# A change to a kernel

A Trainium2 kernel in raw Bass. Each change is traced through the code before it is run; then its result is given, and at the end why.

## The inputs

From the reference program:

~~~python
D_MODEL = 1024
BATCH = 1
SEQ = 512
DEPTH = 1
DEC_BATCH = 8
DEC_SEQ = 8
PAST_LEN = 2048
PAGE_SIZE = 128
D_INNER = 2 * D_MODEL
SSD_HEAD_DIM = 64
SSD_HEADS = D_INNER // SSD_HEAD_DIM
SSD_GROUPS = 8
SSD_STATE = 128
SSD_CONV = 4
SSD_CHUNK = 128
CONV_DIM = D_INNER + 2 * SSD_GROUPS * SSD_STATE
ATT_HEADS = 16
ATT_HEAD_DIM = 64
KV_HEADS = 4
GQA_REP = ATT_HEADS // KV_HEADS
ATT_WIDTH = ATT_HEADS * ATT_HEAD_DIM
KV_WIDTH = KV_HEADS * ATT_HEAD_DIM
MOBA_BLOCK = 256
MOBA_TOPK = 3
Q_BLOCK = 128
ROT_DIM = ATT_HEAD_DIM // 4
ROPE_THETA = 500000.0
MEM_TOKENS = 256
MEM_HEADS = 4
MEM_HEAD_DIM = 256
MEM_WIDTH = MEM_HEADS * MEM_HEAD_DIM
D_FF = 2816
FFN_CONV = 3
N_BRANCH = 3
RMS_EPS = 1e-6
NEG_INF = -1e30
IN_SPLITS = (D_INNER, CONV_DIM, SSD_HEADS, ATT_WIDTH, KV_WIDTH, KV_WIDTH, MEM_WIDTH, N_BRANCH * D_MODEL)
D_IN_PROJ = D_INNER + CONV_DIM + SSD_HEADS + ATT_WIDTH + 2 * KV_WIDTH + MEM_WIDTH + N_BRANCH * D_MODEL
~~~

The reference program's inputs, by name, type and shape:

~~~text
x_prompt: float32 [1, 512, 1024]
x_sample: float32 [8, 8, 1024]
cache_k: float32 [1, 160, 128, 4, 64]
cache_v: float32 [1, 160, 128, 4, 64]
cache_mem_k: float32 [1, 8, 256, 4, 256]
cache_mem_v: float32 [1, 8, 256, 4, 256]
state_ssm: float32 [1, 8, 32, 64, 128]
state_conv: float32 [1, 8, 3, 4096]
state_ffn_conv: float32 [1, 8, 2, 5632]
page_table: int32 [8, 16]
mem_prompt: float32 [1, 256, 1024]
norm1_w: float32 [1, 1024]
w_in: float32 [1, 1024, 11808]
ssd_conv_w: float32 [1, 4, 4096]
ssd_conv_b: float32 [1, 4096]
dt_bias: float32 [1, 32]
a_log: float32 [1, 32]
d_skip: float32 [1, 32]
ssd_norm_w: float32 [1, 2048]
mem_norm_w: float32 [1, 1024]
w_mem_kv: float32 [1, 1024, 2048]
w_ssd_out: float32 [1, 2048, 1024]
w_attn_out: float32 [1, 1024, 1024]
w_mem_out: float32 [1, 1024, 1024]
w_o: float32 [1, 1024, 1024]
norm2_w: float32 [1, 1024]
w_up: float32 [1, 1024, 5632]
ffn_conv_w: float32 [1, 3, 5632]
ffn_conv_b: float32 [1, 5632]
w_down: float32 [1, 2816, 1024]
final_norm_w: float32 [1024]
~~~

## The kernel

This version passes the check below. Parts that the changes do not touch are left out, as marked.

~~~python
from collections import namedtuple
from contextlib import ExitStack
import numpy as np
import concourse.bass as bass
from concourse import mybir
F32 = mybir.dt.float32
F32R = mybir.dt.float32r
ALU = mybir.AluOpType
ACT = mybir.ActivationFunctionType
AX = mybir.AxisListType.X
P = 128
D = 1024
KT = D // P
SEQ = 512
NB, DT = 8, 8
TS = NB * DT
T = SEQ + TS
HALF = T // 2
CH = SEQ // P
HEADS = 32
GROUPS = 8
GH = HEADS // GROUPS
SCONV, FCONV = 4, 3
# ... lines 24 to 33 left out
PAST, PAGE = 2048, 128
NPG = PAST // PAGE
MEM = 256
EPS = 1e-6
NEG = -1e30
def offsets(parts):
    at, out = 0, {}
# ... lines 41 to 44 left out
CST, CST_W = offsets([
# ... lines 46 to 48 left out
CST_A = CST["rot"][0]
FEA, FEA_W = offsets([
# ... lines 51 to 67 left out
FFN_PIECES = (8, 8, 6)
class Chain:
    def __init__(self, eng, sem):
        self.e, self.sem, self.base, self.i, self.per, self.local = eng, sem, 0, None, 0, 0
# ... lines 72 to 79 left out
        self.base, self.local, self.i, self.per = self.base + self.local, 0, i, per
# ... lines 81 to 84 left out
def build_program(nc, io):
    ctx = ExitStack()
    with ctx:
        def sb(name, shape, dt=F32):
            return ctx.enter_context(nc.sbuf_tensor(name, shape, dt))
        def stage_sb(stack, name, shape, dt=F32):
            return stack.enter_context(nc.sbuf_tensor(name, shape, dt))
        def sem(name):
            return ctx.enter_context(nc.semaphore(name))
        cst = sb("cst", [P, CST_A])
        fea = sb("fea", [P, FEA_W])
        xn_hi, xn_lo = sb("xn_hi", [P, KT, T], F32R), sb("xn_lo", [P, KT, T], F32R)
        y_hi, y_lo = sb("y_hi", [P, KT, T], F32R), sb("y_lo", [P, KT, T], F32R)
        merged = sb("merged", [P, KT, T])
# ... lines 99 to 106 left out
        def c_(name, p=P):
            at, w = CST[name]
            return cst[0:p, at:at + w] if at < CST_A else cst_b[0:p, at - CST_A:at - CST_A + w]
# ... lines 110 to 112 left out
        ident, ones = c_("ident"), c_("ones")
        dps = ctx.enter_context(nc.psum_tensor("dps", [P, 2, 2, 512], F32))
        psA = ctx.enter_context(nc.psum_tensor("psA", [P, 512], F32))
        psLE = ctx.enter_context(nc.psum_tensor("psLE", [P, 2, 512], F32))
        psL, psE = psLE[:, 0, :], psLE[:, 1, :]
        psY = ctx.enter_context(nc.psum_tensor("psY", [P, 512], F32))
# ... lines 119 to 121 left out
        dense_full = [sem("dense_full0"), sem("dense_full1")]
        dense_free = [sem("dense_free0"), sem("dense_free1")]
# ... lines 124 to 129 left out
        def stage_end(e, own):
            ended[own] += 1
            count = ended[own]
            e.drain().then_inc(stage_done[own], 1)
            for other in range(3):
                e.wait_ge(stage_done[other], count)
        def from_one(count):
            return count + 1
        def two(ap):
            return ap.rearrange("p (h c) -> p h c", h=2)
        def slot(n0, u, i=0, nb=0):
            return (n0 + u) % 2, (n0 + u) // 2 + i * (nb // 2)
        def pe_dense(pe, tile, hi, lo, nk=KT, width=T, ready=None, part=None):
            par, k0 = tile
            first, end = part or (0, nk)
            if first == 0:
                pe.wait_ge(w_split[par], from_one(k0 + 1))
                pe.wait_ge(dense_free[par], k0)
            spans = [(0, 0, width)] if width <= 512 and width != T else [(0, 0, HALF), (1, HALF, HALF)]
            for k in range(first, end):
                if ready:
                    pe.wait_ge(ready[0], ready[1] + k)
                wh, wl = w_hi[:, par, k * P:(k + 1) * P], w_lo[:, par, k * P:(k + 1) * P]
                for j, (w, a) in enumerate(((wh, hi), (wh, lo), (wl, hi))):
                    for b, c0, cw in spans:
                        mm = pe.matmul(dps[:, par, b, 0:cw], w, a[:, k, c0:c0 + cw],
                                       start=(k == 0 and j == 0), stop=(k == nk - 1 and j == 2))
            if end == nk:
                mm.then_inc(dense_full[par], 1)
        nstream = [0]
        def take(count):
            n = nstream[0]
            nstream[0] += count
            return n
# ... lines 164 to 166 left out
        def norm_stage(name, src, wname, hi, lo, width=T, ready={}, plain=None, summed=None, meanwhile=None):
# ... lines 168 to 290 left out
        def cols(ap2, off, w=1):
            return ap2[:, bass.ds(off, w)]
# ... lines 293 to 724 left out
        dt_e, dt_l, dt_t, dt_f = (sem(f"dt_{k}") for k in ("exp", "ln", "tr", "full"))
# ... lines 726 to 844 left out
        def merge_stage(name):
            st = ExitStack()
            gth = stage_sb(st, f"{name}_gth", [P, 2, T])
            tmp = stage_sb(st, f"{name}_tmp", [P, 2, T])
            st.close()
            n0 = take(2 * KT)
            before = merges[0] * KT
            merges[0] += 1
            def pe_f(pe):
                with pe.Fori(0, KT // 2) as i:
                    for u in range(4):
                        gate = u % 2 == 0
                        pe_dense(pe, slot(n0, u, i, 4), xn_hi if gate else y_hi, xn_lo if gate else y_lo)
            def act_f(act):
                with act.Fori(0, KT // 2) as i:
                    for u in (0, 2):
                        par, k0 = slot(n0, u, i, 4)
                        act.wait_ge(merged_done, i * 2 + before)
                        act.wait_ge(dense_full[par], from_one(k0 + 1))
                        act.activation(two(gth[:, u // 2, :]), dps[:, par, :, 0:HALF], ACT.Tanh, scale=0.5).then_inc(dense_free[par], 1)
            def dve_f(dve):
                link = chains["dve"]
                with dve.Fori(0, KT // 2) as i:
                    link.enter(i, 2)
                    for j in range(2):
                        gp, gk = slot(n0, 2 * j, i, 4)
                        par, k0 = slot(n0, 2 * j + 1, i, 4)
                        mv = merged[:].rearrange("p k t -> p (k t)")[:, bass.ds((i * 2 + j) * T, T)]
                        dve.wait_ge(dense_free[gp], gk + 1)
                        dve.wait_ge(dense_full[par], from_one(k0 + 1))
                        ps = dps[:, par, :, 0:HALF]
                        dve.scalar_tensor_tensor(two(tmp[:, j, :]), two(gth[:, j, :]), 1.0, ps, ALU.add, ALU.mult).then_inc(dense_free[par], 1)
                        dve.wait_ge(dense_free[par], k0 + 1)
                        link(dve.tensor_tensor(mv, mv, tmp[:, j, :], ALU.add))
                        dve.sem_inc(merged_done, 1)
                link.leave(KT // 2)
            return Stage(pe_f, act_f, dve_f)
        def merge_first():
# ... lines 883 to 899 left out
            def dve_f(dve):
# ... lines 901 to 904 left out
                dve.wait_ge(dense_free[par], k0 + 1)
                for m in range(KT):
                    par, k0 = MIXER_AT["late", 0, m]
                    mv, t = merged[:, m, :], tmp[:, m % 2, :]
                    dve.wait_ge(dense_full[par], from_one(k0 + 1))
                    dve.tensor_tensor(two(t), two(mv), dps[:, par, :, 0:HALF], ALU.add).then_inc(dense_free[par], 1)
                    dve.wait_ge(dense_free[par], k0 + 1)
                    dve.scalar_tensor_tensor(mv, gates[m], 1.0, t, ALU.add, ALU.mult).then_inc(merged_done, 1)
            return Stage(pe_f, act_f, dve_f)
        merge0 = merge_first()
# ... lines 915 to 924 stand in the diff
        raw, ropet = ps_("raw", [P, T]), ps_("ropet", [P, T])
        ident_r, causal_r = ps_("ident_r", [P, P], F32R), ps_("causal_r", [P, P], F32R)
        k_hi, k_lo = ps_("k_hi", [P, 2, SEQ], F32R), ps_("k_lo", [P, 2, SEQ], F32R)
        keys_only = ExitStack()
        vs = stage_sb(keys_only, "vs", [P, 2, T])
# ... lines 930 to 938 left out
        vt_full, vt_copied = sem("vt_full"), sem("vt_copied")
        kv_out, cst_b_in = sem("kv_out"), sem("cst_b_in")
        n_kv = take(4)
        def rope(dve, link, dst, n_done, n_rot, banks=psLE):
            dve.wait_ge(rot_full, n_rot)
            dve.tensor_tensor(two(ropet[:]), two(c_("sin")), banks[:, :, 0:HALF], ALU.mult)
            link(dve.tensor_tensor(dst, raw[:], c_("cos"), ALU.mult))
            dve.tensor_tensor(dst, dst, ropet[:], ALU.add).then_inc(rope_done, 1)
            dve.wait_ge(rope_done, n_done)
        def pe_rot(pe, src, mat, done, banks=psLE):
            for b in range(2):
                mm = pe.matmul(banks[:, b, 0:HALF], mat, src[:, b * HALF:(b + 1) * HALF], start=True, stop=True)
            mm.then_inc(done, 1)
        def pe_kv(pe):
            def rotated(j):
                par, k0 = slot(n_kv, j)
                pe.wait_ge(dense_free[par], k0 + 1)
# ... lines 956 to 960 left out
            pe_dense(pe, slot(n_kv, 2), xn_hi, xn_lo)
            rotated(1)
            pe_dense(pe, slot(n_kv, 3), xn_hi, xn_lo)
            par, k0 = slot(n_kv, 3)
            pe.wait_ge(dense_free[par], k0 + 1)
            for c in range(CH):
                bank = psA if c < 2 else psY
                for j in range(2):
# ... lines 969 to 976 stand in the diff
                act.wait_ge(rope_done, j + 1)
                act.activation(k_hi[:, j, :], ks[:, j, 0:SEQ], ACT.Copy).then_inc(khi_ready, 1)
            def value(u):
                par, k0 = slot(n_kv, u)
                act.wait_ge(dense_full[par], from_one(k0 + 1))
                act.activation(two(vs[:, u - 2, :]), dps[:, par, :, 0:HALF], ACT.Copy).then_inc(dense_free[par], 1)
            act.dma_start(cst_b[:], io["cst"][:, CST_A:CST_W]).then_inc(cst_b_in, 16)
            for u in range(2):
                par, k0 = slot(n_kv, u)
                act.wait_ge(dense_full[par], from_one(k0 + 1))
                if u:
                    act.wait_ge(rope_done, 1)
                act.activation(two(raw[:]), dps[:, par, :, 0:HALF], ACT.Copy).then_inc(dense_free[par], 1)
# ... lines 990 to 993 left out
            for u in (2, 3):
                par, k0 = slot(n_kv, u)
                act.wait_ge(dense_free[par], k0 + 1)
            act.dma_start(io["kv_t"][:, 2:4, :], vs[:]).then_inc(kv_out, 16)
            act.dma_start(io["kv_t"][:, 0:2, :], ks[:]).then_inc(kv_out, 16)
            act.wait_ge(kv_out, 32)
        def dve_kv(dve):
# ... lines 1001 to 1004 left out
            dve.tensor_copy(causal_r[:], c_("causal")).then_inc(masks_ready, 1)
            for j in range(2):
                rope(dve, link, ks[:, j, :], j + 1, j + 1)
            for j in range(2):
                dve.wait_ge(khi_ready, j + 1)
                dve.tensor_tensor(k_lo[:, j, :], ks[:, j, 0:SEQ], k_hi[:, j, :].bitcast(F32), ALU.subtract).then_inc(klo_ready, 1)
            dve.wait_ge(vt_full, 1)
# ... lines 1012 to 1018 stand in the diff
        yhi_ready, ylo_ready = sem("yhi_ready"), sem("ylo_ready")
        qhi_ready, qlo_ready, qbd_done = sem("qhi_ready"), sem("qlo_ready"), sem("qbd_done")
        def pair_bank(t, i):
            return psLE if i % 2 == 0 else dps[:, slot(n_q, t)[0]]
# ... lines 1023 to 1033 left out
        def pe_rotate(pe, t):
            par, k0 = slot(n_q, t)
            pe.wait_ge(dense_free[par], k0 + 1)
            pe_rot(pe, raw, c_("rot"), rot_full, dps[:, par])
        def pe_scores_q(pe, t, i):
            bank, q, j = pair_bank(t, i), t % 2, t // 4
# ... lines 1040 to 1044 left out
            for n, (a, b) in enumerate(((q_hi2, k_hi), (q_lo2, k_hi), (q_hi2, k_lo))):
                for hh in range(2):
                    rows = slice(hh * 64, hh * 64 + 64)
# ... lines 1048 to 1103 left out
        def act_exp_q(act, t, i):
            act.wait_ge(s_max, t * CH + i + 1)
            for hh in range(2):
                ins = act.activation(probs(i)[:, hh, :], pair_bank(t, i)[:, hh, 0:(i + 1) * P], ACT.Exp, bias=nmax[:, i, hh:hh + 1],
                                     accum_out=psum_[:, i, hh:hh + 1])
            ins.then_inc(s_exp, 1)
        def act_turned(act, t, i):
            for n, heads in enumerate(turn_groups(i)):
                act.wait_ge(t_full, turns_before(t, i) + n + 1)
                dst = prob_t[:, heads[0]:heads[-1] + 1, 0:i + 1, i * P:(i + 1) * P]
                src = psA[:, 0:len(heads) * (i + 1) * P].rearrange("p (h k q) -> p h k q", h=len(heads), q=P)
# ... lines 1115 to 1144 left out
        def dve_sample_q(dve, t):
            j, u = t // 4, t % 4
            for g in range(2):
                rows, col = slice(g * 64, g * 64 + 64), g * 32 + u * DT
# ... lines 1149 to 1159 left out
        def dve_y_q(dve, t):
            dve.wait_ge(yhi_ready, t + 1)
            dve.tensor_tensor(y_lo[:, t, 0:SEQ], psY[:], y_hi[:, t, 0:SEQ].bitcast(F32), ALU.subtract).then_inc(ylo_ready, 1)
        def dve_q(dve):
# ... lines 1164 to 1184 left out
                    dve_sample_q(dve, t + 1)
            dve_norm_q(dve, link, KT - 1, 3)
            dve_y_q(dve, KT - 1)
# ... lines 1188 to 1401 stand in the diff
        vm = ms("vm", [P, 2, D])
        kc = ms("kc", [P, NB, 2, MEM])
        vc = ms("vc", [P, NB, 2, MEM])
# ... lines 1405 to 1408 left out
        normm = norm_stage("normm", memx, "memn", y_hi, y_lo, width=MEM, ready={0: ((mem_in, 16),)})
# ... lines 1410 to 1413 left out
        def pe_mem(pe):
# ... lines 1415 to 1418 left out
            for par in range(2):
                pe.wait_ge(dense_free[par], (n_mem + 2 * KT) // 2 if (n_mem % 2 == 0) else (n_mem + 2 * KT + 1 - par) // 2)
            for kt in range(2):
                for j in range(KT):
# ... lines 1423 to 1425 left out
                    bank = psA if r % 2 == 0 else psY
# ... lines 1427 to 1443 left out
        def dve_mem(dve):
            for r in range(4):
                dve.wait_ge(vmt_full, r + 1)
                bank = psA if r % 2 == 0 else psY
# ... lines 1448 to 1469 left out
        def pe_scores_h(pe, h, i):
            bank = h_bank(i)
            if i == "sample":
# ... lines 1473 to 1476 left out
                for half in range(2):
                    for kt in range(2):
                        for r in range(4):
                            rows, at = quarter(half, r)
# ... lines 1481 to 1667 left out
        def dve_residual(dve, n0, link=None, done=None):
# ... lines 1669 to 1759 left out
        def ffn_part(j0, count, first, ahead):
            skip = 0 if first else 1
# ... lines 1762 to 1765 left out
            done = norm_count[0] * KT
# ... lines 1767 to 1803 left out
        yt = stage_sb(fo_, "yt", [P, KT, T])
# ... lines 1805 to 1808 left out
        def act_out(act):
            act.dma_start(io["ftails"], ftails[:].rearrange("p n k -> p (n k)")).then_inc(out_done, 16)
            for part in range(4):
                act.wait_ge(norm_sems[5], y_from + 2 * part + 2)
                at = slice(2 * part, 2 * part + 2)
                act.dma_start(io["y_t"][:, at, :], yt[:, at, :]).then_inc(out_done, 16)
# ... lines 1815 to 1824 stand in the diff
            pool.sem_inc(w_taken, 1)
            pool.tensor_scalar(w_hi[:, par, :], w_raw[:, par, :], 1.0, 1.0, ALU.mult, ALU.mult).then_inc(w_hi_done, 1)
            pool.wait_ge(w_hi_done, i * 2 + (par + 1))
            for piece in range(4):
# ... lines 1829 to 1863 stand in the diff
            norm1.pe(pe)
            pe_dense(pe, MIXER_AT["dt", 0, 0], xn_hi, xn_lo, ready=(norm_lo, 1))
            stage_end(pe, 0)
# ... lines 1867 to 1869 left out
            stage_end(pe, 0)
            pe_kv(pe)
            stage_end(pe, 0)
# ... lines 1873 to 1880 stand in the diff
            stage_end(pe, 0)
            pe_mem(pe)
            stage_end(pe, 0)
            pe_h(pe)
            stage_end(pe, 0)
            merge2.pe(pe)
            stage_end(pe, 0)
# ... lines 1888 to 1898 left out
        def _(act):
            act.sem_inc(f_hi, 1)
# ... lines 1901 to 1903 left out
            stage_end(act, 1)
            act_dt(act)
            act_mixer(act)
# ... lines 1907 to 1922 stand in the diff
            act_mem(act)
            stage_end(act, 1)
            act_h(act)
            stage_end(act, 1)
            merge2.act(act)
            stage_end(act, 1)
# ... lines 1929 to 1939 left out
        def _(dve):
            dve.sem_inc(f_a, 1)
            dve.sem_inc(f_conv, 1)
            chains["dve"] = Chain(dve, dve_step)
            norm1.dve(dve)
            stage_end(dve, 2)
# ... lines 1946 to 1948 left out
            stage_end(dve, 2)
            dve_kv(dve)
            stage_end(dve, 2)
# ... lines 1952 to 1959 stand in the diff
            dve_mem(dve)
            stage_end(dve, 2)
            dve_h(dve)
            stage_end(dve, 2)
            merge2.dve(dve)
            stage_end(dve, 2)
# ... lines 1966 to 1975 left out
def weight_stream(w_in, w_ssd_out, w_attn_out, w_mem_kv, w_mem_out, w_o, w_up, w_down):
    tiles = []
    def add(w, column, row=0):
        tile = np.zeros((D, P), w.dtype)
        block = w[row:row + D, column:column + P]
        tile[:block.shape[0], :block.shape[1]] = block
        tiles.append(tile.reshape(KT, P, P).transpose(1, 0, 2).reshape(P, D))
# ... lines 1983 to 1987 left out
    gate_at = qm_at + D
# ... lines 1989 to 1994 left out
    across = np.concatenate([heads_across(t) for t in range(KT)])
    def branch(number, w):
        for m in range(KT):
            add(w_in, gate_at + number * D + m * P)
            add(w, m * P)
    for kind, g, m in MIXER:
        if kind == "dt":
            add(w_in, dt_at)
        elif kind == "in":
            add(w_in, in_columns(g)[m])
        elif kind == "gate":
            add(w_in, gate_at + m * P)
        else:
            add(w_ssd_out, m * P, 0 if kind == "out" else D)
    for column in (k_at, k_at + P, v_at, v_at + P):
        add(w_in, column)
# ... lines 2011 to 2017 stand in the diff
        add(w_in, qm_at + m * P)
    branch(2, w_mem_out)
# ... lines 2020 to 2022 left out
    for piece, count in enumerate(FFN_PIECES):
        first, last = piece == 0, piece == len(FFN_PIECES) - 1
        for _ in range(count + first - last):
# ... lines 2026 to 2031 left out
def constants():
    out = np.zeros((P, CST_W), np.float32)
    def put(name, a):
        at, _ = CST[name]
        out[:a.shape[0], at:at + a.shape[1]] = a
    i, s, e, b = np.arange(P), np.arange(TS), np.arange(DT), np.arange(NB)
    same = s[:, None] // DT == s[None] // DT
# ... lines 2039 to 2045 left out
    rot, swap = np.zeros((P, P)), np.zeros((P, P))
# ... lines 2047 to 2053 left out
    at = np.arange(2 * TS - DT)[None] - (TS - DT)
# ... lines 2055 to 2059 left out
    cos, sin = np.ones((P, T)), np.zeros((P, T))
    for row in (0, 8, 64, 72):
# ... lines 2062 to 2069 left out
def per_feature(inp):
    out = np.zeros((P, FEA_W), np.float32)
    def put(name, a):
        at, _ = FEA[name]
# ... lines 2074 to 2077 left out
    def rows(a, tiles):
# ... lines 2079 to 2116 left out
    arrays, io = {}, {}
# ... lines 2118 to 2120 left out
        io[name] = nc.dram_tensor(f"{name}_dram", a.shape, mybir.dt.from_np(a.dtype), kind="ExternalInput").ap()
    for name, shape in outs.items():
        io[name] = nc.dram_tensor(f"{name}_dram", shape, F32, kind="ExternalOutput").ap()
# ... lines 2124 to 2142 left out
~~~

## The check

Each version is built for the chip and then run in the instruction-level simulator with its race detector on. The run must end, and the outputs must be finite and agree with the reference within bounds. A version can fail by a data race, a semaphore race, a deadlock, NaN or inf, wrong values, a read of memory that it has not written, or a refusal by the build. The simulator fills memory that was never written with NaN and refuses most reads of bytes that still belong to an earlier tile.

## Change 1, to the kernel above

~~~diff
--- before.py
+++ after.py
@@ -915,10 +915,9 @@
         att = ExitStack()
         as_ = lambda n, s, d=F32: stage_sb(att, n, s, d)
         ks = as_("ks", [P, 2, T])
-        v_new = as_("v_new", [TS, 256])
+        v_new = as_("v_new", [P, 256])
         cst_b = as_("cst_b", [P, CST_W - CST_A])
         qbd = as_("qbd", [P, 2, NB, 64])
-        ys = as_("ys", [64, 16, TS])
         pro = ExitStack()
         ps_ = lambda n, s, d=F32: stage_sb(pro, n, s, d)
         v_tok = ps_("v_tok", [P, CH, 256])
@@ -969,8 +968,9 @@
                     mm = pe.transpose(bank[:, (c % 2) * 256 + j * P:(c % 2) * 256 + (j + 1) * P], vs[:, j, c * P:(c + 1) * P], ident)
             mm.then_inc(vt_full, 1)
             pe.wait_ge(vt_copied, 1)
-            for j in range(2):
-                mm = pe.transpose(psA[0:TS, j * P:(j + 1) * P], vs[:, j, SEQ:T], ident)
+            for half in range(2):
+                for j in range(2):
+                    mm = pe.matmul(psA[half * TS:half * TS + TS, j * P:(j + 1) * P], vs[:, j, SEQ:T], ident, start=True, stop=True)
             mm.then_inc(vt_full, 1)
         def act_kv(act):
             def key_high(j):
@@ -1012,7 +1012,7 @@
             dve.tensor_copy(v_tok[:, 0:2, :], psA[:].rearrange("p (c f) -> p c f", c=2))
             dve.tensor_copy(v_tok[:, 2:4, :], psY[:].rearrange("p (c f) -> p c f", c=2)).then_inc(vt_copied, 1)
             dve.wait_ge(vt_full, 2)
-            dve.tensor_copy(v_new[:], psA[0:TS, 0:256]).then_inc(vt_copied, 1)
+            dve.tensor_copy(v_new[:], psA[:, 0:256]).then_inc(vt_copied, 1)
         n_q = take(KT)
         s_full, s_max, s_exp, p_norm = sem("s_full"), sem("s_max"), sem("s_exp"), sem("p_norm")
         t_full, t_copied, pv_full = sem("t_full"), sem("t_copied"), sem("pv_full")
@@ -1188,214 +1188,291 @@
             dve.wait_ge(ylo_ready, KT)
             dve.wait_ge(qbd_done, KT)
         n_pages_at = nstream[0]
+        n_gate1, n_late1 = take(KT), take(KT)
+        CHUNKS = NPG // 4
+        STEPS_S = NB * CHUNKS
         sam = ExitStack()
         sa = lambda n, s, d=F32: stage_sb(sam, n, s, d)
+        kpg = [None] + [sa(f"kpg{c}", [P, 4, 256]) for c in range(1, CHUNKS)]
+        vpg = sa("vpg", [P, CHUNKS, 4, 256])
+        pt_s = sa("pt_s", [P, 2, 4, P])
+        own, pt_own, own_out, prod = sa("own", [P, NB, TS]), sa("pt_own", [P, CH, P]), sa("own_out", [P, NB, 64]), sa("prod", [P, 8, 64])
+        gates1 = sa("gates1", [P, KT, T])
+        nbm, ssum, gs = sa("nbm", [P, NB, 9]), sa("ssum", [P, NB, 9]), sa("gs", [P, NB, 8])
+        cmp1, cmp2, rank, skip = sa("cmp1", [P, 8, 8]), sa("cmp2", [P, 8, 8]), sa("rank", [P, 8]), sa("skip", [P, 8])
+        nm, factor, share, total = sa("nm", [P, 1]), sa("factor", [P, 9]), sa("share", [P, 9]), sa("total", [P, 2])
+        red, yo = sa("red", [P, 64]), sa("yo", [P, 64])
         ptab = sa("ptab", [1, NB * NPG], mybir.dt.int32)
-        kpg = sa("kpg", [P, 2, 4, 256])
-        vpg = sa("vpg", [P, 4, 4, 256])
-        sc = sa("sc", [P, 2, PAST + TS])
-        pt_s = sa("pt_s", [P, NPG, P])
-        pt_own = sa("pt_own", [TS, P])
-        qb = sa("qb", [P, 2, 64])
-        gs, bmx, cmp1, cmp2 = sa("gs", [P, 8]), sa("bmx", [P, 9]), sa("cmp1", [P, 8, 8]), sa("cmp2", [P, 8, 8])
-        rank, bias, nm, ssum = sa("rank", [P, 8]), sa("bias", [P, 9]), sa("nm", [P, 1]), sa("ssum", [P, 9])
-        total = sa("total", [P, 2])
-        yf = pt_s[:, 0:CH, :].rearrange("p c (k t) -> p (c k) t", k=2)
-        yo = sa("yo", [P, 64])
-        def yf_flat(r0, r1):
-            return by_pair(pt_s[r0:r1, 0:CH, :].rearrange("p c (k t) -> p (c k t)", k=2))
+        kpg[0] = sa("kpg0", [P, 4, 256])
+        tables = cst_b[:, CST["cos"][0] - CST_A:CST["cos"][0] - CST_A + 2 * T].rearrange("p (u t) -> p u t", u=2)
+        sc = tables[:, :, 0:512]
         sam.close(); att.close()
-        k_landed, v_landed = ([sem(f"{k}_landed{slot_}") for slot_ in range(n)] for k, n in (("k", 2), ("v", 4)))
-        pt_in, b_qb, b_s, b_sc, b_own, b_bias, b_exp = (sem(f"b_{k}") for k in ("pt", "qb", "s", "sc", "own", "bias", "exp"))
-        b_t, b_tc, b_pv, b_yo, b_vused, b_yt, b_ys = (sem(f"b_{k}") for k in ("t", "tc", "pv", "yo", "vused", "yt", "ys"))
-        sw_s, sw_y = sem("sw_s"), sem("sw_y")
-        sam_start = sem("sam_start")
-        def load_pages(dma, b, c, buf, src, landed, used, count):
-            _, pages = nc.values_load_multi_w_load_instructions(ptab[0:1, bass.ds(b * NPG + c * 4, 4)], engines=(dma.engine,),
+        k_landed, v_landed = ([sem(f"{k}_landed{slot_}") for slot_ in range(CHUNKS)] for k in "kv")
+        pt_in, sam_start = sem("pt_in"), sem("sam_start")
+        b_s, b_sum, b_exp, b_t, b_tc, b_vused = (sem(f"b_{k}") for k in ("s", "sum", "exp", "t", "tc", "vused"))
+        b_rank, b_factor, b_taken, b_yo, b_out, b_yhi, b_ylo = (
+            sem(f"b_{k}") for k in ("rank", "factor", "taken", "yo", "out", "yhi", "ylo"))
+        own_s, own_ready, own_exp, own_t, own_tc, own_pv, own_done = (
+            sem(f"own_{k}") for k in ("s", "ready", "exp", "t", "tc", "pv", "done"))
+        gate1_done = sem("gate1_done")
+        def load_pages(dma, n, buf, src, landed, used, count):
+            _, pages = nc.values_load_multi_w_load_instructions(ptab[0:1, n * 4:n * 4 + 4], engines=(dma.engine,),
                                                                 min_val=0, max_val=src.shape[0] - 1)
-            dma.wait_ge(used, count)
+            if count > 0:
+                dma.wait_ge(used, count)
             for k in range(4):
-                dma.dma_start(buf[:, c % len(landed), k, :], src[bass.ds(pages[k], 1), :, :].rearrange("o p f -> (o p) f")).then_inc(landed[c % len(landed)], 16)
-        def sp_keys(sp):
+                dma.dma_start(buf[:, k, :], src[bass.ds(pages[k], 1), :, :].rearrange("o p f -> (o p) f")).then_inc(landed, 16)
+        def load_keys(dma, n):
+            load_pages(dma, n, kpg[n % CHUNKS], io["k_pages"], k_landed[n % CHUNKS], b_s, n - CHUNKS + 1)
+        def load_values(dma, n):
+            load_pages(dma, n, vpg[:, n % CHUNKS], io["v_pages"], v_landed[n % CHUNKS], b_vused, n - CHUNKS + 1)
+        def sp_pages(sp):
             sp.wait_ge(sam_start, 1)
             sp.dma_start(ptab[:], io["page_table"]).then_inc(pt_in, 16)
             sp.wait_ge(pt_in, 16)
-            with sp.Fori(0, NB) as b:
-                for c in range(4):
-                    load_pages(sp, b, c, kpg, io["k_pages"], k_landed, b_s, from_one(b * 5 + (c - 1 if c >= 2 else 0)))
+            load_keys(sp, 0)
+            sp.wait_ge(sam_start, 2)
+            for b in range(NB):
+                for c in range(CHUNKS):
+                    if b or c:
+                        load_keys(sp, b * CHUNKS + c)
+                    if c == 2:
+                        load_tile(sp, n_gate1 + b + 2)
+                load_values(sp, b * CHUNKS + 3)
         def pool_values(pool):
             pool.wait_ge(pt_in, 16)
-            with pool.Fori(0, NB) as b:
-                for c in range(4):
-                    load_pages(pool, b, c, vpg, io["v_pages"], v_landed, b_vused, b * 4 + (c + 1))
-        own_sc = dps[:, 1, 1, 0:TS]
-        def pe_scores(pe, b, c):
-            if c == CHUNKS:
-                pe.wait_ge(b_own, b)
+            pool.wait_ge(sam_start, 2)
+            for b in range(NB):
+                for c in range(3):
+                    load_values(pool, b * CHUNKS + c)
+                    if b and c == 1:
+                        split_tile(pool, n_gate1 + b + 1)
+        spare = slot(n_gate1, 1)[0]
+        own_score = dps[:, spare, 0, :].rearrange("p (b t) -> p b t", b=NB)
+        own_turn = dps[:, spare, 1, :]
+        def pe_own_scores(pe):
+            for b in range(NB):
                 for m in range(2):
-                    mm = pe.matmul(dps[m * 64:m * 64 + 64, 1, 1, 0:TS], qb[:, m, :], ks[:, m, SEQ:T], start=True, stop=True)
-                mm.then_inc(b_s, 1)
-                return
-            if c == 0:
-                pe.wait_ge(b_qb, b + 1)
-            pe.wait_ge(k_landed[c % 2], b * 128 + (c // 2 + 1) * 64)
-            pe.wait_ge(b_sc, b * 4 + (c - 1 if c >= 2 else 0))
+                    mm = pe.matmul(dps[m * 64:m * 64 + 64, spare, 0, b * TS:(b + 1) * TS], qbd[:, m, b, :], ks[:, m, SEQ:T],
+                                   start=True, stop=True)
+            mm.then_inc(own_s, 1)
+        def pe_own_turns(pe):
+            pe.wait_ge(own_exp, 1)
+            for i in range(CH):
+                mm = pe.transpose(own_turn[:, i * P:(i + 1) * P], own[:].rearrange("p b t -> p (b t)")[:, i * P:(i + 1) * P], ident)
+            mm.then_inc(own_t, 1)
+        def pe_own_values(pe):
+            pe.wait_ge(own_tc, 1)
+            for b in range(NB):
+                rows = slice(b % 2 * TS, b % 2 * TS + TS)
+                for kv in range(4):
+                    at = slice(kv * 32, kv * 32 + 32)
+                    mm = pe.matmul(dps[at, spare, 0, b * 64:(b + 1) * 64], pt_own[rows, b // 2, at], v_new[rows, kv * 64:kv * 64 + 64],
+                                   start=True, stop=True)
+            mm.then_inc(own_pv, 1)
+        def pe_scores(pe, n):
+            pe.wait_ge(k_landed[n % CHUNKS], (n // CHUNKS + 1) * 64)
+            if n >= 2:
+                pe.wait_ge(b_exp, n - 1)
             for m in range(2):
-                mm = pe.matmul(psLE[m * 64:m * 64 + 64, c % 2, :].rearrange("p (k t) -> p k t", k=4), qb[:, m, :],
-                               kpg[:, c % 2, :, m * P:(m + 1) * P], start=True, stop=True)
+                mm = pe.matmul(psLE[m * 64:m * 64 + 64, n % 2, :].rearrange("p (k t) -> p k t", k=4), qbd[:, m, n // CHUNKS, :],
+                               kpg[n % CHUNKS][:, :, m * P:(m + 1) * P], start=True, stop=True)
             mm.then_inc(b_s, 1)
-        def pe_turn(pe, b, q, c):
-            if c == CHUNKS:
-                pe.wait_ge(b_tc, b * 5 + 3)
-                pe.matmul(psA[0:TS, 0:P], sc[:, q, PAST:], ident, start=True, stop=True).then_inc(b_t, 1)
-                return
-            if c == 0:
-                pe.wait_ge(b_exp, b + 1)
-            pe.wait_ge(b_tc, b * 5 + (c - 1 if c >= 2 else 0))
-            bank = psA if c % 2 == 0 else psY
+        def pe_turn(pe, n):
+            pe.wait_ge(b_exp, n + 1)
+            if n:
+                pe.wait_ge(b_tc, n)
             for k in range(4):
-                mm = pe.transpose(bank[:, k * P:(k + 1) * P], sc[:, q, (c * 4 + k) * P:(c * 4 + k + 1) * P], ident)
+                mm = pe.transpose(psA[:, k * P:(k + 1) * P], sc[:, n % 2, k * P:(k + 1) * P], ident)
             mm.then_inc(b_t, 1)
-        def pe_values(pe, b, c):
-            out = [dps[kv * 32:kv * 32 + 32, 0, 0, 0:64] for kv in range(4)]
-            pe.wait_ge(b_tc, b * 5 + (c + 1))
-            if c == CHUNKS:
+        def pe_values(pe, n):
+            b, c = divmod(n, CHUNKS)
+            pe.wait_ge(b_tc, n + 1)
+            pe.wait_ge(v_landed[c], b * 64 + 64)
+            if c == 0 and b:
+                pe.wait_ge(b_taken, b)
+            for k in range(4):
+                blk = (c * 4 + k) // 2
                 for kv in range(4):
-                    mm = pe.matmul(out[kv], pt_own[:, kv * 32:kv * 32 + 32], v_new[:, kv * 64:kv * 64 + 64], start=False, stop=True)
-                mm.then_inc(b_pv, 1)
-                return
-            if c == 0:
-                pe.wait_ge(b_yo, b)
-            pe.wait_ge(v_landed[c], b * 64 + 64)
-            for k in range(4):
-                for kv in range(4):
-                    mm = pe.matmul(out[kv], pt_s[:, c * 4 + k, kv * 32:kv * 32 + 32], vpg[:, c, k, kv * 64:kv * 64 + 64],
-                                   start=(c == 0 and k == 0), stop=False)
+                    at = slice(kv * 32, kv * 32 + 32)
+                    mm = pe.matmul(psY[at, blk * 64:(blk + 1) * 64], pt_s[:, n % 2, k, at], vpg[:, c, k, kv * 64:kv * 64 + 64],
+                                   start=(k % 2 == 0), stop=(k % 2 == 1))
             mm.then_inc(b_vused, 1)
-        CHUNKS = NPG // 4
-        out_t = dps[0:64, 1, 0, 0:P]
+        def out_bank(b):
+            return slot(n_gate1, min(b, NB - 2))
         def pe_out(pe, b):
+            par, k0 = out_bank(b)
             pe.wait_ge(b_yo, b + 1)
-            pe.matmul(out_t, yo[:], ident, start=True, stop=True).then_inc(b_yt, 1)
-        def pe_both(pe, b, q, ahead=True, first=False):
-            for step in range(CHUNKS + 3):
-                if step == 1 and not first:
+            pe.wait_ge(dense_free[par], k0 + 1)
+            if b == NB - 1:
+                pe.wait_ge(b_ylo, b)
+            for g in range(2):
+                own_heads = ident.rearrange("p (m g r) -> p m g r", m=2, g=2)[:, :, g, :]
+                mm = pe.matmul(dps[g * 64:g * 64 + 64, par, 0, 0:64].rearrange("p (m r) -> p m r", m=2), yo[:], own_heads,
+                               start=True, stop=True)
+            mm.then_inc(b_out, 1)
+        def pe_gate1(pe, i, part):
+            if part == 0 and i == 1:
+                pe.wait_ge(own_done, 1)
+            if part == 0 and i >= 2:
+                pe.wait_ge(b_ylo, i - 1)
+            pe_dense(pe, slot(n_gate1, i), xn_hi, xn_lo, part=(part * 2, part * 2 + 2))
+        def pe_s(pe):
+            pe_own_scores(pe)
+            for n in range(STEPS_S + 2):
+                b, c = divmod(n, CHUNKS)
+                if n < STEPS_S:
+                    pe_scores(pe, n)
+                if c == 3 and b >= 1:
                     pe_out(pe, b - 1)
-                if ahead and step <= CHUNKS:
-                    pe_scores(pe, b + 1, step)
-                if 1 <= step <= CHUNKS + 1:
-                    pe_turn(pe, b, q, step - 1)
-                if step >= 2:
-                    pe_values(pe, b, step - 2)
-        def act_scores(act, b, q, c):
-            act.wait_ge(b_s, from_one(b * 5 + (c + 1)))
-            act.activation(sc[:, q, c * 512:(c + 1) * 512], psLE[:, c % 2, :], ACT.Copy).then_inc(b_sc, 1)
-        def act_exp(act, b, q):
-            act.wait_ge(b_bias, b + 1)
-            for n in range(8):
-                act.activation(sc[:, q, n * 256:(n + 1) * 256], sc[:, q, n * 256:(n + 1) * 256], ACT.Exp, bias=bias[:, n:n + 1],
-                               accum_out=ssum[:, n:n + 1])
-            act.activation(sc[:, q, PAST:], sc[:, q, PAST:], ACT.Exp, bias=nm[:, 0:1], accum_out=ssum[:, 8:9]).then_inc(b_exp, 1)
-        def act_values(act, b, c):
-            if c == 0:
-                act.wait_ge(b_pv, b)
-            act.wait_ge(b_t, b * 5 + (c + 1))
-            if c < CHUNKS:
-                bank = psA if c % 2 == 0 else psY
-                act.activation(pt_s[:, 4 * c:4 * c + 4, :], bank[:].rearrange("p (k r) -> p k r", k=4), ACT.Copy).then_inc(b_tc, 1)
-                return
-            act.activation(pt_own[:], psA[0:TS, 0:P], ACT.Copy).then_inc(b_tc, 1)
-        def act_both(act, b, q, ahead=True):
-            act_exp(act, b, q)
-            for step in range(CHUNKS + 2):
-                if ahead and step < CHUNKS:
-                    act_scores(act, b + 1, 1 - q, step)
-                if step >= 1:
-                    act_values(act, b, step - 1)
-        def dve_queries(dve, b):
-            dve.tensor_copy(qb[:], qbd[:].rearrange("p m b c -> p m (b c)")[:, :, bass.ds(b * 64, 64)]).then_inc(b_qb, 1)
-        def dve_scores(dve, link, b, q):
-            for c in range(4):
-                dve.wait_ge(b_sc, b * 4 + (c + 1))
-                blk = sc[:, q, c * 512:(c + 1) * 512].rearrange("p (n k) -> p n k", n=2)
-                link(dve.tensor_reduce(gs[:, 2 * c:2 * c + 2], blk, AX, ALU.add))
-                link(dve.tensor_reduce(bmx[:, 2 * c:2 * c + 2], blk, AX, ALU.max))
-            dve.wait_ge(b_s, from_one(b * 5 + 5))
-            mask = cols(cst_b, CST["own"][0] - CST_A + (TS - DT) - b * DT, TS)
-            dve.tensor_tensor(sc[:, q, PAST:], own_sc, mask, ALU.add).then_inc(b_own, 1)
-            dve.wait_ge(b_own, b + 1)
-            link(dve.tensor_reduce(bmx[:, 8:9], sc[:, q, PAST:], AX, ALU.max))
-            gm = gs[:].rearrange("p (o m) -> p o m", o=1).to_broadcast([P, 8, 8])
-            gn = gs[:].rearrange("p (n o) -> p n o", o=1).to_broadcast([P, 8, 8])
-            link(dve.tensor_tensor(cmp1[:], gm, gn, ALU.is_gt))
+                if b < NB - 1:
+                    pe_gate1(pe, b, c)
+                if n >= STEPS_S:
+                    pe_gate1(pe, NB - 1, c)
+                if n == 1:
+                    pe_own_turns(pe)
+                if 1 <= n <= STEPS_S:
+                    pe_turn(pe, n - 1)
+                if n == 3:
+                    pe_own_values(pe)
+                if n >= 2:
+                    pe_values(pe, n - 2)
+            pe_gate1(pe, NB - 1, 2)
+            pe_out(pe, NB - 1)
+            pe_gate1(pe, NB - 1, 3)
+            for m in range(KT):
+                pe_dense(pe, slot(n_late1, m), y_hi, y_lo, ready=(b_ylo, NB) if m == 0 else None)
+        def act_exp(act, n):
+            b, c = divmod(n, CHUNKS)
+            act.wait_ge(b_sum, n + 1)
+            if n >= 2:
+                act.wait_ge(b_t, n - 1)
+            for j in range(2):
+                at = slice(j * 256, j * 256 + 256)
+                blk = 2 * c + j
+                ins = act.activation(sc[:, n % 2, at], psLE[:, n % 2, at], ACT.Exp, bias=nbm[:, b, blk:blk + 1],
+                                     accum_out=ssum[:, b, blk:blk + 1])
+            ins.then_inc(b_exp, 1)
+        def act_turned_s(act, n):
+            act.wait_ge(b_t, n + 1)
+            if n >= 2:
+                act.wait_ge(b_vused, n - 1)
+            act.activation(pt_s[:, n % 2].rearrange("p k r -> p (k r)"), psA[:], ACT.Copy).then_inc(b_tc, 1)
+        def act_factor(act, b):
+            act.wait_ge(b_rank, b + 1)
+            act.activation(factor[:], nbm[:, b, :], ACT.Exp, bias=nm[:, 0:1], scale=-1.0).then_inc(b_factor, 1)
+        def out_of(b):
+            return dps[:, out_bank(b)[0], 0, 0:64].rearrange("p (k t) -> p k t", k=KT)
+        def sample_of(y, b):
+            return y[:, :, SEQ + b * DT:SEQ + (b + 1) * DT]
+        def act_y_s(act, b):
+            act.wait_ge(b_out, b + 1)
+            act.activation(sample_of(y_hi, b), out_of(b), ACT.Copy).then_inc(b_yhi, 1)
+        def act_gate1(act, i):
+            par, k0 = slot(n_gate1, i)
+            act.wait_ge(dense_full[par], from_one(k0 + 1))
+            act.activation(two(gates1[:, i, :]), dps[:, par, :, 0:HALF], ACT.Tanh, scale=0.5).then_inc(dense_free[par], 1)
+        def act_s(act):
+            act.sem_inc(sam_start, 1)
+            act.wait_ge(own_ready, 1)
+            act.activation(own[:], own[:], ACT.Exp).then_inc(own_exp, 1)
+            for n in range(STEPS_S + 1):
+                b, c = divmod(n, CHUNKS)
+                if c == 0 and b:
+                    act_factor(act, b - 1)
+                if c == 3 and b:
+                    act_y_s(act, b - 1)
+                if n < STEPS_S:
+                    act_exp(act, n)
+                if n == 1:
+                    act.wait_ge(own_t, 1)
+                    act.activation(pt_own[:].rearrange("p i r -> p (i r)"), own_turn, ACT.Copy).then_inc(own_tc, 1)
+                if n:
+                    act_turned_s(act, n - 1)
+                if n == 3:
+                    act.wait_ge(own_pv, 1)
+                    act.activation(own_out[:], own_score, ACT.Copy).then_inc(own_done, 1)
+                if c == 3 and b < NB - 1:
+                    act_gate1(act, b)
+            act_y_s(act, NB - 1)
+            act_gate1(act, NB - 1)
+            act.wait_ge(b_ylo, NB)
+        def dve_own(dve, link):
+            dve.wait_ge(own_s, 1)
+            for b in range(NB):
+                mask = cols(cst_b, CST["own"][0] - CST_A + (TS - DT) - b * DT, TS)
+                ins = dve.tensor_tensor(own[:, b, :], own_score[:, b, :], mask, ALU.add)
+            link(ins)
+            link(dve.tensor_reduce(nbm[:, :, 8], own[:], AX, ALU.max, negate=True))
+            dve.tensor_tensor(own[:], own[:], nbm[:, :, 8:9].to_broadcast([P, NB, TS]), ALU.add).then_inc(own_ready, 1)
+        def dve_scores(dve, n):
+            b, c = divmod(n, CHUNKS)
+            dve.wait_ge(b_s, n + 1)
+            blk = psLE[:, n % 2, :].rearrange("p (n k) -> p n k", n=2)
+            dve.tensor_reduce(nbm[:, b, 2 * c:2 * c + 2], blk, AX, ALU.max, negate=True)
+            dve.tensor_reduce(gs[:, b, 2 * c:2 * c + 2], blk, AX, ALU.add).then_inc(b_sum, 1)
+        def dve_rank(dve, link, b):
+            gm = gs[:, b:b + 1, :].to_broadcast([P, 8, 8])
+            gn = gs[:, b, :].rearrange("p (n o) -> p n o", o=1).to_broadcast([P, 8, 8])
+            dve.wait_ge(b_sum, b * CHUNKS + CHUNKS)
+            dve.tensor_tensor(cmp1[:], gm, gn, ALU.is_gt)
             link(dve.tensor_tensor(cmp2[:], gm, gn, ALU.is_equal))
             link(dve.tensor_tensor(cmp2[:], cmp2[:], c_("blk_lt").rearrange("p (n m) -> p n m", n=8), ALU.mult))
             link(dve.tensor_tensor(cmp1[:], cmp1[:], cmp2[:], ALU.add))
             link(dve.tensor_reduce(rank[:], cmp1[:], AX, ALU.add))
-            link(dve.tensor_scalar(bias[:, 0:8], rank[:], 3.0, NEG, ALU.is_ge, ALU.mult))
-            link(dve.tensor_tensor(bmx[:, 0:8], bmx[:, 0:8], bias[:, 0:8], ALU.add))
-            link(dve.tensor_reduce(nm[:], bmx[:], AX, ALU.max, negate=True))
-            dve.tensor_scalar(bias[:, 0:8], bias[:, 0:8], nm[:, 0:1], None, ALU.add).then_inc(b_bias, 1)
-        def dve_norm(dve, link, b):
-            dve.wait_ge(b_exp, b + 1)
-            link(dve.tensor_reduce(total[:, 0:1], ssum[:], AX, ALU.add))
+            link(dve.tensor_scalar(skip[:], rank[:], 3.0, -NEG, ALU.is_ge, ALU.mult))
+            dve.wait_ge(b_exp, b * CHUNKS + CHUNKS)
+            link(dve.tensor_tensor(nbm[:, b, 0:8], nbm[:, b, 0:8], skip[:], ALU.add))
+            dve.tensor_reduce(nm[:], nbm[:, b, :], AX, ALU.min).then_inc(b_rank, 1)
+        def dve_factor(dve, link, b):
+            dve.wait_ge(b_factor, b + 1)
+            link(dve.tensor_tensor(share[:], factor[:], ssum[:, b, :], ALU.mult))
+            link(dve.tensor_reduce(total[:, 0:1], share[:], AX, ALU.add))
             link(dve.reciprocal(total[:, 1:2], total[:, 0:1]))
-        def dve_values(dve, b):
-            dve.wait_ge(b_pv, b + 1)
-            dve.tensor_scalar(yo[:], dps[:, 0, 0, 0:64], total[:, 1:2], None, ALU.mult).then_inc(b_yo, 1)
-        def dve_out(dve, b):
-            dve.wait_ge(b_yt, b + 1)
-            dve.tensor_copy(ys[:, :, bass.ds(b * DT, DT)], out_t.rearrange("p (h t) -> p h t", h=16)).then_inc(b_ys, 1)
-        def pe_s(pe):
-            pe.sem_inc(b_vused, 4)
-            for c in range(CHUNKS + 1):
-                pe_scores(pe, 0, c)
-            pe_both(pe, 0, 0, first=True)
-            for b in range(1, NB - 1):
-                pe_both(pe, b, b % 2)
-            pe_both(pe, NB - 1, 1, ahead=False)
-            pe_out(pe, NB - 1)
-            pe.wait_ge(b_ys, NB)
-            pe.matmul(by_pair(psL[:]), c_("swap", 64), heads_of(1), start=True, stop=True).then_inc(sw_s, 1)
-        def by_pair(ap):
-            return ap.rearrange("p (j u t) -> p j u t", j=2, u=4)
-        def heads_of(g):
-            return ys[:].rearrange("p (j g u) t -> p j g u t", j=2, g=2)[:, :, g, :, :]
-        def act_s(act):
-            act.sem_inc(sam_start, 1)
-            for c in range(CHUNKS):
-                act_scores(act, 0, 0, c)
-            for b in range(NB - 1):
-                act_both(act, b, b % 2)
-            act_both(act, NB - 1, 1, ahead=False)
-            act.wait_ge(sw_y, 1)
-            act.activation(y_hi[:, :, SEQ:T], yf, ACT.Copy).then_inc(yhi_ready, 1)
+            link(dve.tensor_scalar(factor[:], factor[:], total[:, 1:2], None, ALU.mult))
+        def dve_join(dve, link, b):
+            dve.wait_ge(b_vused, b * CHUNKS + CHUNKS)
+            dve.tensor_tensor(prod[:], psY[:].rearrange("p (n d) -> p n d", n=8),
+                              factor[:, 0:8].rearrange("p (n o) -> p n o", o=1).to_broadcast([P, 8, 64]), ALU.mult).then_inc(b_taken, 1)
+            dve.wait_ge(b_taken, b + 1)
+            link(dve.tensor_reduce(red[:], prod[:].rearrange("p n d -> p d n"), AX, ALU.add))
+            if b == 0:
+                dve.wait_ge(own_done, 1)
+            if b:
+                dve.wait_ge(b_out, b)
+            dve.scalar_tensor_tensor(yo[:], own_out[:, b, :], factor[:, 8:9], red[:], ALU.mult, ALU.add).then_inc(b_yo, 1)
+        def dve_y_s(dve, b):
+            dve.wait_ge(b_yhi, b + 1)
+            dve.tensor_tensor(sample_of(y_lo, b), out_of(b), sample_of(y_hi, b).bitcast(F32), ALU.subtract).then_inc(b_ylo, 1)
         def dve_s(dve):
             link = chains["dve"]
-            dve_queries(dve, 0)
-            dve_scores(dve, link, 0, 0)
-            dve_queries(dve, 1)
-            dve_norm(dve, link, 0)
-            dve_scores(dve, link, 1, 1)
-            dve_values(dve, 0)
-            for b in range(1, NB - 1):
-                dve_queries(dve, b + 1)
-                dve_norm(dve, link, b)
-                dve_out(dve, b - 1)
-                dve_scores(dve, link, b + 1, (b + 1) % 2)
-                dve_values(dve, b)
-            dve_norm(dve, link, NB - 1)
-            dve_out(dve, NB - 2)
-            dve_values(dve, NB - 1)
-            dve_out(dve, NB - 1)
-            dve.wait_ge(b_ys, NB)
-            dve.wait_ge(sw_s, 1)
-            dve.tensor_copy(yf_flat(0, 64), heads_of(0))
-            dve.tensor_copy(yf_flat(64, P), by_pair(psL[64:P])).then_inc(sw_y, 1)
-            dve.wait_ge(sw_y, 1)
-            dve.wait_ge(yhi_ready, KT + 1)
-            link(dve.tensor_tensor(y_lo[:, :, SEQ:T], yf, y_hi[:, :, SEQ:T].bitcast(F32), ALU.subtract))
-        merge1 = merge_stage("m1")
+            dve_own(dve, link)
+            for n in range(STEPS_S + 2):
+                b, c = divmod(n, CHUNKS)
+                if n < STEPS_S:
+                    dve_scores(dve, n)
+                if n == 2:
+                    dve.wait_ge(own_exp, 1)
+                    link(dve.tensor_reduce(ssum[:, :, 8], own[:], AX, ALU.add))
+                if c == 0 and b:
+                    dve_factor(dve, link, b - 1)
+                if c == 1 and b:
+                    dve_join(dve, link, b - 1)
+                if c == 3 and b:
+                    dve_y_s(dve, b - 1)
+                if c == 3:
+                    dve_rank(dve, link, b)
+            dve_y_s(dve, NB - 1)
+            for i in range(KT):
+                gp, gk = slot(n_gate1, i)
+                par, k0 = slot(n_late1, i)
+                mv, t = merged[:, i, :], tables[:, i % 2, :]
+                dve.wait_ge(dense_free[gp], gk + 1)
+                dve.wait_ge(dense_full[par], from_one(k0 + 1))
+                dve.scalar_tensor_tensor(two(t), two(gates1[:, i, :]), 1.0, dps[:, par, :, 0:HALF], ALU.add, ALU.mult).then_inc(dense_free[par], 1)
+                dve.wait_ge(dense_free[par], k0 + 1)
+                dve.tensor_tensor(mv, mv, t, ALU.add).then_inc(gate1_done, 1)
+            dve.wait_ge(gate1_done, KT)
         mm_ = ExitStack()
         ms = lambda n, s, d=F32: stage_sb(mm_, n, s, d)
         km = ms("km", [P, KT, MEM])
@@ -1815,10 +1892,11 @@
         final_waits = [(ssm_out, GROUPS * 32), (kv_out, 32), (memkv_out, 32), (out_done, 96)]
         block = ctx.enter_context(nc.Block())
         n_tiles = nstream[0]
-        ahead_of_pages = (n_pages_at + 2) // 2
         def load(sp, i, par):
             sp.wait_ge(w_split[par], from_one(i))
             sp.dma_start(w_raw[:, par, :], io["wstream"][bass.ds(i * 2 + par, 1), :, :].rearrange("o p c -> (o p) c")).then_inc(w_landed[par], 16)
+        def load_tile(sp, n):
+            load(sp, n // 2, n % 2)
         def split(pool, i, par):
             pool.wait_ge(dense_full[par], from_one(i))
             pool.wait_ge(w_landed[par], i * 16 + 16)
@@ -1829,35 +1907,32 @@
                 at = slice(piece * D // 4, (piece + 1) * D // 4)
                 ins = pool.tensor_tensor(w_lo[:, par, at], w_raw[:, par, at], w_hi[:, par, at].bitcast(F32), ALU.subtract)
             ins.then_inc(w_split[par], 1)
+        def split_tile(pool, n):
+            split(pool, n // 2, n % 2)
+        def stream(eng, one, first, end):
+            if first % 2:
+                one(eng, first // 2, 1)
+            with eng.Fori((first + 1) // 2, end // 2) as i:
+                for par in range(2):
+                    one(eng, i, par)
+            if end % 2:
+                one(eng, end // 2, 0)
         @block.sync
         def _(sp):
-            with sp.Fori(0, ahead_of_pages) as i:
-                for par in range(2):
-                    load(sp, i, par)
-            sp_keys(sp)
-            with sp.Fori(ahead_of_pages, n_tiles // 2) as i:
-                for par in range(2):
-                    load(sp, i, par)
-            if n_tiles % 2:
-                load(sp, n_tiles // 2, 0)
+            stream(sp, load, 0, n_gate1 + 2)
+            sp_pages(sp)
+            stream(sp, load, n_gate1 + 2 + NB, n_tiles)
             for written, count in final_waits:
                 sp.wait_ge(written, count)
         @block.gpsimd
         def _(pool):
             pool.sem_inc(w_split[0], 1)
             pool.sem_inc(w_split[1], 1)
-            with pool.Fori(0, ahead_of_pages) as i:
-                for par in range(2):
-                    split(pool, i, par)
+            stream(pool, split, 0, n_gate1 + 2)
             pool_values(pool)
-            with pool.Fori(ahead_of_pages, n_tiles // 2) as i:
-                for par in range(2):
-                    split(pool, i, par)
-            if n_tiles % 2:
-                split(pool, n_tiles // 2, 0)
+            stream(pool, split, n_gate1 + 1 + NB, n_tiles)
         @block.tensor
         def _(pe):
-            pe.sem_inc(b_s, 1)
             pe.sem_inc(dense_full[0], 1)
             pe.sem_inc(dense_full[1], 1)
             pe.wait_ge(cst_in, 16)
@@ -1873,8 +1948,6 @@
             pe_q(pe)
             stage_end(pe, 0)
             pe_s(pe)
-            stage_end(pe, 0)
-            merge1.pe(pe)
             stage_end(pe, 0)
             normm.pe(pe)
             pe_dense(pe, slot(n_mem, 0), y_hi, y_lo, width=MEM, ready=mem_ready)
@@ -1907,16 +1980,15 @@
             merge0.act(act)
             act_states_out(act)
             stage_end(act, 1)
+            act.sem_inc(sam_start, 1)
             act_kv(act)
             stage_end(act, 1)
             act_q(act)
             stage_end(act, 1)
             act_s(act)
-            stage_end(act, 1)
             act.dma_start(memx[:], io["mem_t"]).then_inc(mem_in, 16)
             load_head(act, 0, kc, io["mem_kt"], kc_in)
             load_head(act, 0, vc, io["mem_v"], vc_in)
-            merge1.act(act)
             stage_end(act, 1)
             normm.act(act)
             stage_end(act, 1)
@@ -1952,8 +2024,6 @@
             dve_q(dve)
             stage_end(dve, 2)
             dve_s(dve)
-            stage_end(dve, 2)
-            merge1.dve(dve)
             stage_end(dve, 2)
             normm.dve(dve)
             stage_end(dve, 2)
@@ -2011,7 +2081,10 @@
     w_q = w_in[:, q_at:q_at + D][:, across]
     for m in range(KT):
         add(w_q, m * P)
-    branch(1, w_attn_out[across])
+    for m in range(KT):
+        add(w_in, gate_at + D + m * P)
+    for m in range(KT):
+        add(w_attn_out[across], m * P)
     for m in range(2 * KT):
         add(w_mem_kv, m * P)
     for m in range(KT):
~~~

### Trace

**Step 1. Hunks in order.**
- `v_new` grows to 128 partitions and `ys` goes.
- `pe_kv` writes the sample values into both halves of psA by matmul.
- `dve_kv` copies all of psA's first 256 columns.
- The sample stage is rewritten. Its tiles include `kpg` 0 to 3, `vpg`, `pt_s`, `own*`, `gates1`, `nbm` and `factor`. `sc` and the merge temporaries are views of `cst_b`. Loops are unrolled over 32 steps, with banks psLE, psA, psY and dps. Semaphores include `b_*`, `own_*` and `gate1_done`.
- Branch 1's merge is folded in: gates at `n_gate1`, output tiles at `n_late1`.
- SP and GpSimd stream helpers interleave weight tiles with pages.
- merge1 and its barriers go, and a first `sam_start` increment is added.
- The weight order becomes eight gates, then eight `w_attn_out` tiles.

**Step 2. `v_new`.** For half 0 and 1, `psA[half * TS:half * TS + TS, j * P:(j + 1) * P]` fills partitions 0-63 and 64-127, columns 0-255. Each matmul has K=128 and M=64, with `start=True, stop=True`. A later `start` clears bits only, and each group is already complete. `vt_full` still gets one increment, and the copy reads exactly the bytes written.

**Step 3. Weight order and counts.** `take(KT)` twice gives gates n_gate1+0..7 and outputs +8..15, matching the two new `add` loops. SP streams tiles below n_gate1+2. `load_tile(sp, n_gate1 + b + 2)` gives +2..+9 for b=0..7, and the resumed stream starts at +10. GpSimd splits below +2, then +2..+8 for b=1..7, then resumes at +9. No tile is skipped or repeated.

**Step 4. Can the interleaved streams block each other?**
- Trip b=0: loading +2 needs tile +0 split, which the first stream did.
- Trip b=2: loading +4 needs +2 split. GpSimd does that at b=1 after gate 0's matmuls, which end at PE step 3.
- Last trip, b=7: loading +9 needs +7 split, done at GpSimd's b=6 after gate 5, which ends at PE step 23.
- Key chunk n waits for `b_s` n-3, and value chunk n for `b_vused` n-3. Both are met by steps already issued.

These close.

**Step 5. Early key load.** `sam_start` 1 comes after the mixer's barrier, so `ptab` and `kpg0` may be filled while the q stage runs. They are allocated after about 60 KB of other sample tiles. The full size of `pro` and the line that closes it are left out, so disjointness cannot be settled here. The remaining pages wait for `sam_start` 2, from `act_s` after the q barrier.

**Step 6. Score pipeline.** At n=0 and 1, PE writes the two psLE banks. At n=2, `pe.wait_ge(b_exp, n - 1)` asks for 1, so bank 0 has been exponentiated. ACT's exp waits `b_sum` n+1, which follows both DVE reductions. `sc[:, n % 2]` is rewritten only after `b_t` n-1, and `pt_s[:, n % 2]` only after `b_vused` n-1. psA is rewritten only after `b_tc` n. At n=31 the same arithmetic holds, and PE runs to n=33 to drain values 30 and 31.

**Step 7. Softmax arithmetic.** `nbm` holds negated block maxima. `skip` adds 1e30 to blocks of rank 3 or more, so `min` picks the negated overall maximum. `scale=-1.0` with bias `nm` then gives exp(block max minus overall max), and zero for skipped blocks. psY groups open and close per 64-column block, since `start=(k % 2 == 0)` and `stop=(k % 2 == 1)`. No unfinished group loses its bits.

**Step 8. Own tokens.** `own_score` and `own_turn` lie in gate 1's parity. Gate 1's part 0 waits `own_done`, which ACT gives at n=3 after `own_pv`. PE issues that producer at its own n=3, so the wait closes.

One concern stays. `pe_own_values` uses rows 0-63 for even b and 64-127 for odd b, all into one bank and the same quadrants. The Trainium skill's PSUM page says different row tiles must not write one bank at once. No wait separates b=0 from b=1, so a bank conflict is possible here.

**Step 9. Output banks.** At n=7, `pe_out(0)` waits `b_yo` 1 and gate 0's `dense_free`, given by ACT at n=3. Gate 2, which reuses the bank, waits `b_ylo` 1. At n=31, `pe_out(6)` uses gate 6's pair. `pe_out(7)` shares it after `b_ylo` 7, while gate 7 holds the other pair. ACT, PE and DVE form no cycle: `dve_join(7)` falls at n=33, and its `b_yo` reaches 8 before `pe_out(7)` needs it.

**Step 10. How far does `b_ylo` count?** Its only printed increment is in `dve_y_s`: `ALU.subtract).then_inc(b_ylo, 1)`. DVE calls that for b=0..6 at n=7, 11, ..., 31, and once more with `dve_y_s(dve, NB - 1)`. The total is 8. ACT's closing `act.wait_ge(b_ylo, NB)` is therefore met.

**Step 11. Who waits for more than 8?** The output tiles run `pe_dense(pe, slot(n_late1, m), y_hi, y_lo, ready=(b_ylo, NB) if m == 0 else None)`. `part` is absent, so `first, end = part or (0, nk)` gives 0 and 8. Inside the k loop stands `pe.wait_ge(ready[0], ready[1] + k)`. With `ready[1]` = 8, the waits are:
- k=0: `b_ylo` at least 8, met;
- k=1: at least 9;
- k=7: at least 15.

The form suits a semaphore raised once per k tile, as `ready=(norm_lo, 1)` is used. `b_ylo` is raised once per batch, and all eight increments are already spent at k=0.

Could anything supply a ninth? After `dve_y_s(dve, NB - 1)` DVE enters the merge loop. Its first trip waits `dense_full` of tile n_late1, which PE raises only after k=7. ACT goes on to its DMA starts and `stage_end`, where it waits for PE's `stage_done`. SP and GpSimd never raise `b_ylo`. PE stops at k=1 for ever, and DVE and ACT wait behind it.

**Step 12. Remaining places.** DVE's merge temporaries reuse `tables`, the bytes of `sc`. Their last reader, the turn of step 31, precedes `b_yo` 8 through the values, so reuse is ordered. The merge code itself is sound but unreachable past its first wait.

**Step 13. Weighing.** The wait for 9 on a semaphore that ends at 8 occurs on every schedule. The row-tile overlap in `pe_own_values` would come earlier in time but is only possible, and the overlay of `kpg0` is undecided on the printed lines. The forecast is a hang on PE in the first attention output tile, at k=1.

Verdict before the run: it deadlocks (chance of passing: 3 in 100).

### Result

The version failed with a data race.

~~~text
PsumBankConflict: PSUM bank conflict (core 0): PE WRITE(dps) and the earlier PE WRITE(dps) both use PSUM bank 0, partitions 0-31, and nothing orders them: the earlier instruction is PE instruction #5558 and engine PE is only synchronized with PE instructions through #5523. PSUM collision: two Tensor Engine matmuls from different row tiles (stationary operands at SBUF partitions 0 and 64, tiling mode 64x32) write the same PSUM bank quadrant (partitions 0-31 and 0-31) without ordering. The PE array runs different row tiles of one tiling mode concurrently; on trn2 this is NRT error 1004 (PSUM_COLLISION) at 4 or more fp32 columns per matmul and silently wrong sums at 1-2 columns.
Prior Instruction I-10293 :  PE Matmult wait:S[own_tc]>=1 out=[dt.float32@dps_set:[[2048, 32], [1, 64]]] in=[dt.float32@v_new_set:[[256, 64], [1, 64]], dt.float32@pt_own_set:[[512, 64], [1, 32]]] start_tensor_calc=True stop_tensor_calc=True tile_size=(64, 32) tile_position=(0, 0) 
Current Instruction I-10297 :  PE Matmult out=[dt.float32@dps_set+64:[[2048, 32], [1, 64]]] in=[dt.float32@v_new_set+16384:[[256, 64], [1, 64]], dt.float32@pt_own_set+32768:[[512, 64], [1, 32]]] start_tensor_calc=True stop_tensor_calc=True tile_size=(64, 32) tile_position=(64, 0) 
~~~

## Trying a fix

Step 8 found it: I-10293 is b=0 (`tile_position=(0, 0)`), I-10297 b=1 (`(64, 0)`), both `kv` 0 in `pe_own_values`, bank 0, partitions 0-31. Even batches must finish before odd ones start. Step 11's wait for nine `b_ylo` increments, hidden behind this, is mended too.

~~~diff
--- before.py
+++ after.py
@@ -1264,11 +1264,14 @@
         def pe_own_values(pe):
             pe.wait_ge(own_tc, 1)
-            for b in range(NB):
-                rows = slice(b % 2 * TS, b % 2 * TS + TS)
-                for kv in range(4):
-                    at = slice(kv * 32, kv * 32 + 32)
-                    mm = pe.matmul(dps[at, spare, 0, b * 64:(b + 1) * 64], pt_own[rows, b // 2, at], v_new[rows, kv * 64:kv * 64 + 64],
-                                   start=True, stop=True)
-            mm.then_inc(own_pv, 1)
+            for half in range(2):
+                rows = slice(half * TS, half * TS + TS)
+                if half:
+                    pe.wait_ge(own_pv, 1)
+                for b in range(half, NB, 2):
+                    for kv in range(4):
+                        at = slice(kv * 32, kv * 32 + 32)
+                        mm = pe.matmul(dps[at, spare, 0, b * 64:(b + 1) * 64], pt_own[rows, b // 2, at], v_new[rows, kv * 64:kv * 64 + 64],
+                                       start=True, stop=True)
+                mm.then_inc(own_pv, 1)
         def pe_scores(pe, n):
             pe.wait_ge(k_landed[n % CHUNKS], (n // CHUNKS + 1) * 64)
@@ -1342,5 +1345,7 @@
             pe_gate1(pe, NB - 1, 3)
             for m in range(KT):
-                pe_dense(pe, slot(n_late1, m), y_hi, y_lo, ready=(b_ylo, NB) if m == 0 else None)
+                if m == 0:
+                    pe.wait_ge(b_ylo, NB)
+                pe_dense(pe, slot(n_late1, m), y_hi, y_lo)
         def act_exp(act, n):
             b, c = divmod(n, CHUNKS)
@@ -1391,5 +1396,5 @@
                     act_turned_s(act, n - 1)
                 if n == 3:
-                    act.wait_ge(own_pv, 1)
+                    act.wait_ge(own_pv, 2)
                     act.activation(own_out[:], own_score, ACT.Copy).then_inc(own_done, 1)
                 if c == 3 and b < NB - 1:
~~~

PE waits for the last even matmul before any odd one, so the two row tiles never meet in a bank; `own_pv` reaches 2 and ACT waits for both. The output tiles wait once for `b_ylo` 8, which is reached. The main risk is what the conflict hid: ACT's early loads of `memx`, `kc` and `vc` now run beside the merge, and might overlay `gates1` or `tables`, as the full layout is not printed. Chance of passing: 77 in 100.

The patched version passed the check.

The run confirms the patch as a whole, in the simulator and not on a chip; neither of its two repairs was tested alone. It cures the fault and keeps the change, giving up overlap between row tiles. "Even batches must finish before odd ones start" overstates: putting odd batches in the bank of `own_turn`, free after `own_tc`, would also do. The forecast's overlay risk guessed at left-out lines; the check reported none.

## Why change 1 failed

The rule that decides is in the Trainium skill's page "PSUM — Partial Sum Buffer": different row tiles may not access one bank at the same time, and software must order them. Disjoint columns do not help.

Before the change, `v_new` and `pt_own` had only `TS` partitions, so every own-value matmul took its operands from partitions 0-63: one row tile, for which queue order is enough.

On a chip. That page measured error 1004 at four or more fp32 columns per matmul, and each here writes 64.

The second fault, read from the code, has its own rule: `pe_dense` adds k to the count in `ready`, so `ready` fits only a semaphore raised once per k tile. For one raised once per batch, a single wait before the loop is the right form.

The trace in hindsight. Step 8 found the cause and cited the rule, yet said only that a conflict "is possible here". Step 13 then ranked it below the hang because a certain fault outranks a possible one, so its forecast of a deadlock was wrong. Its own finding that no wait separates b=0 from b=1 was enough to count on a failure: `pe.wait_ge(own_tc, 1)` stands once before the loop. A checker that objects to missing order meets this at PE's n=3, long before the tiles at `n_late1`.

Step 11's second fault is real by the code: `ready[1] + k` asks 9 at k=1 while `b_ylo` ends at 8. The failing run did not reach it, and the patched version takes the wait out of `ready`, so no run showed the hang itself.

Step 7 says that `min` picks "the negated overall maximum"; it is the negated maximum over the unskipped blocks and the own tokens.

Step 12 says that the merge is unreachable "past its first wait". That wait, on `dense_free[gp]`, is met by gate 0; the one that would block is the second, on `dense_full[par]`.

To carry over. When a change lets matmuls from different row tiles of one tiling mode, such as operands that start at partitions 0 and 64, write one PSUM bank, check for a wait or an explicit drain between the row tiles on the same quadrant; without either, count on this check to refuse it where those matmuls issue.
